# A change to a kernel

A Trainium2 kernel in raw Bass. Each change is traced through the code before it is run; then its result is given, and at the end why.

## The inputs

From the reference program:

~~~python
D_MODEL = 1024
BATCH = 1
SEQ = 512
DEPTH = 1
CHUNK = 64
BAND_CHUNKS = 9
ATTN_HEADS = 8
HEAD_DIM = 64
ATTN_WIDTH = ATTN_HEADS * HEAD_DIM
POOL_WINDOWS = (2, 4, 8, 16)
POOL_GROUPS = len(POOL_WINDOWS)
POOL_WIDTH = D_MODEL // 2
POOL_GROUP_DIM = POOL_WIDTH // POOL_GROUPS
MAX_REL_DIST = 256
N_REL = 2 * MAX_REL_DIST + 1
D_FF = 2816
CONV_WIDTH = 3
N_BRANCH = 2
IN_WIDTH = 3 * ATTN_WIDTH + POOL_WIDTH + N_BRANCH * D_MODEL
EPS = 1e-6
D_MIX = D_MODEL
D_PLE = 256
DA = D_MIX // 2
HA = 4
DA_V = DA // HA
DA_QK = DA_V // 2
DB = D_MIX - DA
HB = 16
DB_H = DB // HB
D_IN = 3 * DA + 3 * DB
GRID_W = 64
WIN_R = 8
WIN_C = 16
Q_COLS = 16
K_COLS = 32
ROPE_THETA = 10000.0
Q_BLOCK = 128
NEG = -1e30
N_GROUPS = 4
EXPERTS_PER_GROUP = 8
N_EXPERTS = N_GROUPS * EXPERTS_PER_GROUP
TOP_K = 2
D_EXPERT = 512
MOE_BLOCK = 128
_drawn_inputs = setup_inputs
def setup_inputs(seed=0):
    out = dict(first_inputs(seed))
    for name, value in second_inputs(seed + 1).items():
        if name != "x":
            out[name + "_2"] = value
    return out
def setup_inputs(seed=0):
    import zlib
    import numpy as np
    out = dict(_drawn_inputs(seed))
    spreads = {}
    factors = {'b_gate': 7.363,
     'rel_bias': 3.162,
     'conv_b': 3.314,
     'g_mix_2': 3.873,
     'g_qa_2': 4.955,
     'g_ka_2': 4.646,
     'lam_q1_2': 3.019,
     'g_sub_2': 5.012,
     'g_qb_2': 8.0,
     'g_kb_2': 8.0,
     'rpb_2': 5.716,
     'g_ffn_2': 3.219,
     'g_plg_2': 32.985,
     'g_ple_2': 35.725}
    for name, (base, spread) in spreads.items():
        noise = np.random.default_rng([zlib.crc32(name.encode()), seed]).standard_normal(out[name].shape)
        drawn = base * np.exp(spread * noise) if base else spread * noise
        out[name] = __import__('jax').numpy.asarray(drawn.astype(out[name].dtype))
    for name, factor in factors.items():
        out[name] = (out[name] * factor).astype(out[name].dtype)
    return out
~~~

## The kernel

This version passes the check below. Parts that the changes do not touch are left out, as marked.

~~~python
from collections import deque
from contextlib import ExitStack
import numpy as np
import concourse.bass as bass
from concourse import mybir
F32 = mybir.dt.float32
F32R = mybir.dt.float32r
I32 = mybir.dt.int32
ACT = mybir.ActivationFunctionType
ALU = mybir.AluOpType
AX = mybir.AxisListType.X
NTOK, D = 512, 1024
TT, KD = 4, 8
# ... lines 14 to 20 stand in the diff
A0 = 14336
NATILE = 6
NS_MOE = 7
NS_ONCE = 5
NE = 32
NPAIR = NE // 2
C = 64
EPS = 1e-6
# ... lines 29 to 44 left out
BIG = {"mix_post": 0, "ffn_post": 1024, "ple": 2048}
for _i, _n in enumerate(("mix_pre", "ffn_pre", "mix2", "ffn2", "plg")):
    BIG[_n] = 3072 + NROWS + 1024 * _i
# ... lines 48 to 61 left out
def unit_order():
    keys = [("in", i) for i in range(8)]
    for i in range(4):
        keys += [("ap", i), ("ga", i), ("gb", i)] if i else [("ga", 0), ("ap", 0), ("gb", 0)]
    keys += [("wo", i) for i in range(4)]
    for us, ds in ffn_order():
        for u in us:
            keys += [("uv", u), ("ug", u)]
        keys += [("dn", d) for d in ds]
# ... lines 71 to 81 stand in the diff
    return keys, ndense
def stagger(count, steps, gap=3):
# ... lines 84 to 89 left out
        self.filled, self.emptied, self.at, self.turn = [0] * 8, [0] * 8, {}, 0
    def put(self, key, banks=range(8), counted=True):
        b = banks[self.turn % len(banks)]
        self.turn += 1
        self.at[key] = (b, self.filled[b], self.emptied[b])
        self.filled[b] += counted
        self.emptied[b] += 1
class Steps:
    def __init__(self, sem):
        self.sem, self.n = sem, 0
    def mark(self, ins):
        ins.then_inc(self.sem, 1)
        self.n += 1
def build(nc, x_d, wd, w1_d, w3_d, w2_d, cols_d, rows_d, cst_d, wr_d, wpg_d, pT_d, tb_d, nb_d, out_d):
    with ExitStack() as ctx:
        def sb(name, shape, dt=F32):
            return ctx.enter_context(nc.sbuf_tensor(name, shape, dt))
        def sem(name):
            return ctx.enter_context(nc.semaphore(name))
# ... lines 109 to 111 left out
        rowb = sb("rowb", [128, D])
# ... lines 113 to 117 left out
        with ExitStack() as s:
            junk = s.enter_context(nc.sbuf_tensor("junk", [128, 2, D], mybir.dt.bfloat16))
        spare = sb("spare", [128, D + 16])
        def overlay(name, o, *shape, dt=F32R):
            with ExitStack() as s:
                if o:
                    s.enter_context(nc.sbuf_tensor(name + "_before", [128, o], F32))
                return s.enter_context(nc.sbuf_tensor(name, [128, *shape], dt))
# ... lines 126 to 132 left out
        S = overlay("S", A0 + 8192, TT, 4 * C)
# ... lines 134 to 141 left out
        M = sb("M", [128, M_SZ])
# ... lines 143 to 154 left out
        def mem(o, *shape):
            n = int(np.prod(shape))
            assert o + n <= M_SZ, (o, shape)
            v = M[:, o:o + n]
            if len(shape) == 2:
                v = v.rearrange("p (a b) -> p a b", a=shape[0])
            if len(shape) == 3:
                v = v.rearrange("p (a b c) -> p a b c", a=shape[0], b=shape[1])
            return v
        def region(o, *shape):
            return mem(R0 + o, *shape)
        def area(o, *shape):
            return mem(A0 + o, *shape)
        o_st = [0]
        def stat(n=1):
            a = st[:, o_st[0]:o_st[0] + n]
            o_st[0] += n
            assert o_st[0] <= 1760
            return a
# ... lines 174 to 178 left out
        d_ident, d_cst, d_cols, d_wpg, d_rows, d_rowb, d_wr, d_pT = (
            sem(n) for n in ("d_ident", "d_cst", "d_cols", "d_wpg", "d_rows", "d_rowb", "d_wr", "d_pT"))
# ... lines 181 to 183 left out
        act_own, dve_own, pool_own = (Steps(sem(n)) for n in ("act_own", "dve_own", "pool_own"))
# ... lines 185 to 196 left out
            sem(n) for n in ("q_spread", "n_neg", "n_exp", "n_norm", "n_pv", "no_hi"))
        o_sq, o_ms, o_sqrt, o_norm, o_hi = (sem(n) for n in ("o_sq", "o_ms", "o_sqrt", "o_norm", "o_hi"))
# ... lines 199 to 205 stand in the diff
        for t in range(TT):
            if t == 2:
# ... lines 208 to 218 left out
        for hp, at in ((1, (4, 5, 6, 7)), (2, (8, 9, 10, 12)), (3, (16, 17, 18, 19))):
            weave_in(("q", hp), *at[:2])
            weave_in(("k", hp), *at[2:])
        for g, at in enumerate(((13, 14), (20, 21), (22, 23), (24, 25))):
# ... lines 223 to 269 left out
        for what in ("h0", "h1", "t0", "hv", "t1"):
# ... lines 271 to 326 left out
        for t in range(TT):
            for h in range(2):
                ps.put(("o2", t, h))
        for t in range(TT):
            for h in range(2):
# ... lines 332 to 345 stand in the diff
                return [("gx", g, kp) for kp in kps if g < NPAIR // 2]
# ... lines 347 to 353 stand in the diff
            MOE += steps_of(p, 0) + gather(0) + scatter(i - 2, 5) + steps_of(p, 1) + scatter(i - 2, 6, 7)
# ... lines 355 to 377 stand in the diff
        for n in range(4):
            for t in range(TT):
                ps.put(("pg", n, t))
        def claim(e, key):
            b, _, emptied = ps.at[key]
            if emptied:
                e.wait_ge(out_of[b], emptied)
            return bank[b], full[b]
        def filled(e, key):
            b, n, _ = ps.at[key]
            e.wait_ge(full[b], n + 1)
            return bank[b], out_of[b]
        def held(key):
            b = ps.at[key][0]
            return bank[b], out_of[b]
        def fills_of(key):
            return full[ps.at[key][0]]
        def taken(e, key):
            b, _, n = ps.at[key]
            e.wait_ge(out_of[b], n + 1)
        keys, NDENSE = unit_order()
        unit = {key: n for n, key in enumerate(keys)}
# ... lines 400 to 433 left out
        for what, *at in MOE:
# ... lines 435 to 441 stand in the diff
        for hp, i in enumerate((0, 3, 5, 6)):
# ... lines 443 to 453 left out
        for g, (_, u) in enumerate(QK):
# ... lines 455 to 459 left out
        for key in [("wo", 0), ("in2", 0), ("in2", 2), ("in2", 4)]:
# ... lines 461 to 477 left out
        def unit_ready(e, n):
            e.wait_ge(w_ready[slot_of[n]], 16 * (slot_round[n] + 1))
# ... lines 480 to 487 left out
        def split_act(e, n):
            hi, _ = split_bufs(n)
            unit_ready(e, n)
            e.activation(hi[:, :], slots[slot_of[n]], ACT.Copy).then_inc(split_hi_done, 1)
        def split_dve(e, n):
            hi, lo = split_bufs(n)
            e.wait_ge(split_hi_done, split_index(n) + 1)
            e.tensor_tensor(lo[:, :], slots[slot_of[n]], hi[:, :], ALU.subtract).then_inc(split_lo_done, 1)
# ... lines 496 to 500 left out
        def split_ready(e, key):
            e.wait_ge(split_lo_done, split_index(unit[key]) + 1)
# ... lines 503 to 513 left out
        NORM_ST = [[[stat(), stat(), stat()] for _ in range(TT)] for _ in range(5)]
        eps = con("eps")
# ... lines 516 to 519 left out
        def load_gain(e, R):
            o = BIG[GAIN_OF[R]]
            e.dma_start(GAIN[R][:, :], rows_d[:, o:o + D].to_broadcast([128, D])).then_inc(d_gain, 16)
        def norm_act(e, R, t, s):
            ss, sq, r = NORM_ST[R][t]
            if s == 0:
                if R == 0:
                    e.wait_ge(d_x[t], 16)
                    e.wait_ge(d_ident, 16)
                if R in (1, 2):
                    e.wait_ge(xadd, 4 * (R - 1) + t + 1)
                if R == 3:
                    taken(e, ("o2", t, 0))
                    taken(e, ("o2", t, 1))
                act_own.mark(e.activation(junk[:, 0, :], X[:, t, :], ACT.Square, accum_out=ss))
                e.wait_ge(act_own.sem, act_own.n)
                e.activation(sq, ss, ACT.Sqrt, scale=1.0 / D, bias=eps).then_inc(n_sqrt, 1)
            if s == 3 and R != 3:
                for h in range(2):
                    b, _ = filled(e, ("n", R, t, h))
                    e.activation(HTH[ht_place(t, h)], b[:, :].rearrange("p (k n) -> p k n", k=4), ACT.Copy).then_inc(n_hi, 1)
            if s == 3 and R == 3:
                b, empties = filled(e, ("n", 3, t, 0))
                e.activation(XNT[ht_place(t, 0)], b[:, :].rearrange("p (k n) -> p k n", k=4), ACT.Copy).then_inc(empties, 1)
        def norm_dve(e, R, t, s):
            ss, sq, r = NORM_ST[R][t]
# ... lines 546 to 556 left out
            if s == 4 and R != 3:
                for h in range(2):
                    b, empties = held(("n", R, t, h))
                    e.wait_ge(n_hi, 2 * (NORM_N[R] + t) + h + 1)
                    e.tensor_tensor(HTL[ht_place(t, h)], b[:, :].rearrange("p (k n) -> p k n", k=4), HTH[ht_place(t, h)],
                                    ALU.subtract).then_inc(empties, 1)
            if s == 3 and R == 3:
                b, empties = filled(e, ("n", 3, t, 1))
# ... lines 565 to 574 stand in the diff
            for h in range(2):
                b, fills = claim(e, ("n", R, t, h))
# ... lines 577 to 583 left out
        RES_ST = [[[stat(2), stat(), stat(), stat()] for _ in range(TT)] for _ in range(2)]
# ... lines 585 to 587 left out
        def res_act(e, Q, t, s):
            ss2, m1, sq, r = RES_ST[Q][t]
            if s == 0 and Q == 0:
                for h in range(2):
                    b, _ = filled(e, ("wo", t, h))
                    e.activation(junk[:, 1, h * 512:(h + 1) * 512], b[:, :], ACT.Square, accum_out=ss2[:, h:h + 1]).then_inc(r_sq, 1)
                e.wait_ge(r_sq, 2 * t + 2)
                act_own.mark(e.activation(m1, ss2[:, 1:2], ACT.Identity, scale=1.0 / D, bias=eps))
                e.wait_ge(act_own.sem, act_own.n)
                e.activation(sq, ss2[:, 0:1], ACT.Sqrt, scale=1.0 / D, bias=m1).then_inc(r_sqrt, 1)
            if s == 0 and Q == 1:
# ... lines 599 to 601 left out
                e.wait_ge(act_own.sem, act_own.n)
                e.activation(sq, ss2[:, 0:1], ACT.Sqrt, scale=1.0 / D, bias=eps).then_inc(r_sqrt, 1)
        def res_dve(e, Q, t, s):
            ss2, m1, sq, r = RES_ST[Q][t]
            tmp = res_tmp(Q, t)
            if s == 0 and Q == 0:
                e.wait_ge(d_rowb, 16)
# ... lines 609 to 613 left out
            if s == 0 and Q == 1:
                for h in range(2):
# ... lines 616 to 618 left out
                    e.tensor_tensor(FACC[:, t, at], b[:, :], FACC[:, t, at], ALU.add).then_inc(empties, 1)
                e.wait_ge(d_rowb, 32)
# ... lines 621 to 624 left out
                e.tensor_tensor(tmp, FACC[:, t, :], rowb[:, :], ALU.mult).then_inc(r_y, 1)
            if s == 1:
# ... lines 627 to 634 left out
                e.scalar_tensor_tensor(out=X[:, t, :], in0=tmp, scalar=r, in1=X[:, t, :], op0=ALU.mult,
                                       op1=ALU.add).then_inc(xadd, 1)
        def gemm3_T(e, key, n0, out, fills, hi, lo, k0=0):
# ... lines 638 to 680 left out
        def evac_act(e, dst, key, scale=None):
            b, empties = filled(e, key)
            e.activation(dst, b[:, :], ACT.Copy, **({} if scale is None else {"scale": scale})).then_inc(empties, 1)
        def evac_dve(e, dst, key, scale=None):
# ... lines 685 to 708 left out
        def load_row(e, name):
            o = BIG[name]
            e.dma_start(rowb[:, :], rows_d[:, o:o + D].to_broadcast([128, D])).then_inc(d_rowb, 16)
# ... lines 712 to 805 left out
        SUMS, pl = [spare[:, 0:528], rowb[:, 0:528]], spare[:, 528:1040]
# ... lines 807 to 848 left out
        def att_act(e):
            e.wait_ge(split_lo_done, NS)
            for i in range(len(ATT) + 3):
                if i < len(ATT):
# ... lines 853 to 857 left out
                    e.activation(P_BUF[i % 3][:, 0:nk], SC[i % 2][:, 0:nk], ACT.Exp, bias=nm,
                                 accum_out=rs).then_inc(a_exp, 1)
# ... lines 860 to 964 left out
        def gate_act(e):
# ... lines 966 to 970 left out
            for i in range(4):
                if i:
                    next_split_act(e, ("ap", i))
                for q, name in enumerate(("ga", "gb")):
                    for j in range(2):
# ... lines 976 to 979 left out
                        e.activation(gate_buf(i, q, j), b[:, :], ACT.Sigmoid,
                                     bias=col("b_gate", 8 * q + 2 * i + j)).then_inc(empties, 1)
# ... lines 982 to 1232 left out
        QK_ST = [[stat(8) for _ in range(3)] for x in range(8)]
        QB_ST = [[stat(64) for _ in range(3)] for G in (2, 3)]
# ... lines 1235 to 1276 left out
        def qk_act(e):
            for G in (0, 1, None):
                u = 4 if G is None else 2 * G
                next_split_act(e, ("in2", u))
                for n in range(TT + 1):
# ... lines 1282 to 1289 left out
                    if n and G is not None:
                        x = 4 * G + n - 1
                        ss, sq, r = QK_ST[x]
# ... lines 1293 to 1297 left out
        def qk_turn_act(e, x):
# ... lines 1299 to 1303 left out
            scale = (0.125, 1.0, gq, col("g_kb"))[G]
            e.activation(dst[:, :, t * 128:(t + 1) * 128], b[:, :].rearrange("p (k n) -> p k n", k=4), ACT.Copy,
                         scale=scale).then_inc(empties, 1)
# ... lines 1307 to 1339 left out
        def qk_scale_dve(e, x):
            G, t = x // 4, x % 4
            ss, sq, r = QK_ST[x]
# ... lines 1343 to 1413 left out
        def woven_dve(e, key):
# ... lines 1415 to 1417 left out
            ss = QB_ST[G - 2][0]
            e.tensor_reduce(ss[:, 16 * t:16 * t + 16], SQ[0].rearrange("p (h d) -> p h d", h=16), AX, ALU.add).then_inc(h_ms, 1)
        def qb_root_act(e, G):
            ss, sq, r = QB_ST[G - 2]
            e.wait_ge(h_ms, 4 * G + 4)
            e.activation(sq, ss, ACT.Sqrt, scale=1.0 / 32, bias=eps).then_inc(h_sqrt, 1)
        def qb_scale_dve(e, G):
            ss, sq, r = QB_ST[G - 2]
# ... lines 1426 to 1441 left out
        OA_ST = [stat(16) for _ in range(3)]
# ... lines 1443 to 1509 left out
        def oa_root_act(e, hs):
            ss, sd, r = OA_ST
# ... lines 1512 to 1514 left out
        def oa_scale_dve(e, n, hs):
            ss, sd, r = OA_ST
# ... lines 1517 to 1710 left out
        def nbr_exp_act(e, i):
# ... lines 1712 to 1715 left out
            for g in range(4):
                e.activation(N_P[i % 3][:, g, :], N_SC[i % 2][:, g, :], ACT.Exp, bias=nm[:, g:g + 1],
                             accum_out=rs[:, g:g + 1]).then_inc(n_exp, 1)
        def nbr_act(e):
            taken(e, ("do", 3))
            for i in range(len(NBR) + 3):
# ... lines 1722 to 1736 left out
                if i >= 3 and NBR[i - 3][1] == 3:
                    hg = NBR[i - 3][0]
                    e.wait_ge(n_pv, i - 2)
                    for jj in range(4):
                        b, _ = held(("no", hg))
                        e.activation(catR[0][:, 4 + hg, :, 16 * jj:16 * jj + 16],
                                     b[:, jj * 128:(jj + 1) * 128].rearrange("p (r c) -> p r c", c=16),
                                     ACT.Copy).then_inc(no_hi, 1)
                if 2 <= i <= len(NBR) + 1:
# ... lines 1746 to 1748 left out
                    for half in range(2):
                        b, empties = filled(e, ("nt", j, half))
                        e.activation(N_PT[j % 2][:, 4 * half:4 * half + 4, :], b[:, :].rearrange("p (g q) -> p g q", g=4),
                                     ACT.Copy).then_inc(empties, 1)
# ... lines 1753 to 1768 left out
        def nbr_dve(e):
            for i in range(len(NBR) + 3):
                if i < len(NBR):
                    nbr_score_dve(e, i)
                if 1 <= i <= len(NBR):
# ... lines 1774 to 1778 left out
                    e.tensor_tensor(P, P, rr.unsqueeze(2).to_broadcast([128, 4, 256]), ALU.mult).then_inc(n_norm, 1)
# ... lines 1780 to 1797 left out
        def out2_pe(e):
# ... lines 1799 to 1810 left out
                route_logits_pe(e, t)
# ... lines 1812 to 1823 stand in the diff
            e.tensor_tensor(dst, b[:, :], dst, ALU.add).then_inc(empties, 1)
        def out2_dve(e):
# ... lines 1826 to 1832 stand in the diff
                norm_dve(e, 3, t, s)
        def out2_pool(e):
# ... lines 1835 to 1846 stand in the diff
                if before == "nbr":
# ... lines 1848 to 1850 left out
                elif before == "out2":
                    filled(e, ("o2", 3, 1))
                elif before < NDENSE:
                    e.wait_ge(split_lo_done, before + 1)
# ... lines 1855 to 1860 stand in the diff
            a = rt_at[0][:, rt_at[1]:rt_at[1] + n]
# ... lines 1862 to 1867 left out
        GL = L[:, :, 0:4]
        gm, gt, gn, goh = rt4(4), rt4(4, 4), rt4(4), rt4(4, 4)
        prod, el, el2, s8, PRE = rt4(4, 32), rt4(4, 8), rt4(4, 8), rt4(4, 8), rt4(4, 32)
        m1, t1, n1, oh1 = rt4(4), rt4(4, 8), rt4(4), rt4(4, 8)
        m2, t2, n2, oh2 = rt4(4), rt4(4, 8), rt4(4), rt4(4, 8)
        mc, cm, nx = rt4(1), rt4(7), rt4(1)
        ge_, gs, gg = rt4(4, 4), rt4(4), rt4(4)
        df, e2_, wa, wb = rt4(4), rt4(4), rt4(4), rt4(4)
# ... lines 1876 to 1878 left out
        def per_token(a, n):
# ... lines 1880 to 1885 stand in the diff
            b, fills = claim(e, ("rl", t))
# ... lines 1887 to 1891 left out
        def route_pe(e):
            b, fills = claim(e, "rlt")
            for t in range(TT):
# ... lines 1895 to 1910 stand in the diff
            dve_own.mark(e.tensor_tensor(t, src, per_token(mx, n), ALU.is_equal))
            e.wait_ge(dve_own.sem, dve_own.n)
            dve_own.mark(e.scalar_tensor_tensor(out=t, in0=t, scalar=-100.0, in1=iota[:, 0:n].unsqueeze(1).to_broadcast([128, 4, n]),
                                                op0=ALU.mult, op1=ALU.add))
# ... lines 1915 to 1919 left out
        def route_dve(e):
# ... lines 1921 to 1945 left out
            for t in range(1, TT):
                e.wait_ge(dve_own.sem, dve_own.n)
                c = e.tensor_tensor(PRE[:, t, :], PRE[:, t - 1, :], SEL[:, t, :], ALU.add)
# ... lines 1949 to 1954 stand in the diff
            e.tensor_reduce(mc, b[:, 128:160], AX, ALU.max).then_inc(empties, 1)
# ... lines 1956 to 1961 stand in the diff
            e.wait_ge(dve_own.sem, dve_own.n)
            e.tensor_copy(nex_i[:, :], nx[0:1, :])
        def weights_act(e):
            e.wait_ge(rt_wexp_in, 1)
            e.activation(ge_, ge_, ACT.Exp).then_inc(rt_wexp, 1)
# ... lines 1967 to 1974 stand in the diff
            dve_own.mark(e.reciprocal(gg, gs))
            e.wait_ge(rt_wexp, 2)
            dve_own.mark(e.tensor_scalar(wa, e2_, 1.0, None, ALU.add))
            e.wait_ge(dve_own.sem, dve_own.n)
            dve_own.mark(e.reciprocal(wa, wa))
# ... lines 1980 to 1989 left out
            for t in range(TT):
                c = e.tensor_tensor(by_group(W32, t), w8[:, t, :].unsqueeze(1).to_broadcast([128, 4, 8]),
                                    goh[:, t, :].unsqueeze(2).to_broadcast([128, 4, 8]), ALU.mult)
            c.then_inc(rt_w32, 1)
        XET = [area(22528 + 2048 * i, 8, 256) for i in range(2)]
        Sw = area(9216, 4, 4 * C)
        SG = [area(19456 + 512 * i, 512) for i in range(2)]
# ... lines 1997 to 2005 stand in the diff
            return slots[slot_of[unit[key]]].rearrange("p (k n) -> p k n", k=k)
        def sc_done(e, p):
            filled(e, ("sc", scat_of[p], 3, 1))
        def moe_pe(e):
            for what, *at in MOE:
                if what == "gx":
                    gather_pe(e, *at)
                if what == "gs":
                    p, = at
                    b, fills = claim(e, ("gs", p))
                    e.wait_ge(m_sw, p // 2 + 1)
# ... lines 2017 to 2021 left out
                if what == "tu":
                    p, = at
                    b, fills = claim(e, ("tu", p))
                    taken(e, ("h3", p))
# ... lines 2026 to 2028 left out
                if what == "down":
# ... lines 2030 to 2037 stand in the diff
                e.wait_ge(n_keep_lo, 4)
            b, fills = claim(e, ("gx", g, kp))
            e.wait_ge(m_s, g + 1)
            for kk in range(2):
                k = 2 * kp + kk
# ... lines 2043 to 2082 left out
        def scatter_pe(e, i, t, h):
# ... lines 2084 to 2088 left out
            b, fills = claim(e, ("sc", i, t, h))
            for p in SCAT[i]:
                for q, Y in enumerate((YH, YL)):
# ... lines 2092 to 2110 stand in the diff
                    b, empties = filled(e, ("gx", g, kp))
                    if g >= 2:
                        filled(e, ("h3", 2 * g - 3))
                    e.activation(XET[g % 2][:, 2 * kp:2 * kp + 2, :].rearrange("p k n -> p (k n)"), b[:, :],
                                 ACT.Copy).then_inc(empties, 1)
# ... lines 2116 to 2121 left out
                if what == "down" and at[1] == 1:
                    p = at[0]
                    taken(e, ("gs", p))
                    if p >= 3:
                        sc_done(e, p - 3)
# ... lines 2127 to 2150 stand in the diff
                    e.tensor_scalar(ST[p % 6][:, :], b[:, :], 0.0, None, ALU.is_gt).then_inc(empties, 1)
                if what == "up" and at[0] == 3 and at[2] == 1:
# ... lines 2153 to 2164 left out
                if what == "down" and at[1] == 1:
                    p = at[0]
                    for h in range(2):
# ... lines 2168 to 2170 left out
                        e.scalar_tensor_tensor(out=YL[p % 3][cut], in0=b[:, :], scalar=WC[p], in1=YH[p % 3][cut], op0=ALU.mult,
                                               op1=ALU.subtract).then_inc(empties, 1)
                if what == "sc":
                    i, t, h = at
                    dst = X[:, t, h * 512:(h + 1) * 512]
# ... lines 2176 to 2186 stand in the diff
            else:
                filled(e, ("gx", g - 1, 3))
                e.wait_ge(m_sw, g)
            for t in range(TT):
# ... lines 2191 to 2210 stand in the diff
                    e.wait_ge(m_s, g + 1)
                    if g == 0:
                        e.wait_ge(rt_w32, 1)
                    else:
                        filled(e, ("gs", 2 * g - 1))
                    for t in range(TT):
# ... lines 2217 to 2230 stand in the diff
                first_loads_sp(e)
                for n in range(2, NDENSE - 2):
                    load_dense(e, n)
# ... lines 2234 to 2239 stand in the diff
                proj_pool(e)
                att_pool(e)
                gate_pool(e)
                wo_pool(e)
                ffn_pool(e)
                ffn_end_pool(e)
                qk_pool(e)
                dif_pool(e)
                nbr_pool(e)
                out2_pool(e)
                moe_pool(e)
            @block.scalar
            def _(e):
                pre_act(e)
                proj_act(e)
                att_act(e)
                gate_act(e)
                wo_act(e)
                ffn_act(e)
                ffn_end_act(e)
                qk_act(e)
                dif_act(e)
                nbr_act(e)
                out2_act(e)
                route_act(e)
                moe_act(e)
            @block.vector
            def _(e):
                pre_dve(e)
                proj_dve(e)
                att_dve(e)
                gate_dve(e)
                wo_dve(e)
                ffn_dve(e)
                ffn_end_dve(e)
                qk_dve(e)
                dif_dve(e)
                nbr_dve(e)
                out2_dve(e)
                route_dve(e)
                moe_dve(e)
            @block.tensor
            def _(e):
                pre_pe(e)
                proj_pe(e)
                att_pe(e)
                gate_pe(e)
                wo_pe(e)
                ffn_pe(e)
                qk_pe(e)
                dif_pe(e)
                nbr_pe(e)
                out2_pe(e)
                route_pe(e)
                moe_pe(e)
        overflow(nc, sem, nex_i, (w1_d, w3_d, w2_d), area, X, (XSH, XSL), OS, RK, W32, iota, col, bank, ident)
# ... lines 2296 to 2312 left out
        def end_act(e):
            for t, s in stagger(TT, 5, 2):
                if t == 3 and s == 0:
# ... lines 2316 to 2321 stand in the diff
                    split_act(e, unit["plg", n + 2])
                b, empties = filled(e, ("pg", n, t))
# ... lines 2324 to 2326 left out
        def end_dve(e):
            for t, s in stagger(TT, 5, 2):
                if t == 3 and s == 1:
# ... lines 2330 to 2335 stand in the diff
                cs, tmp = slice(n * 256, (n + 1) * 256), TMP[i % 3]
                taken(e, ("pg", n, t))
                dve_own.mark(e.tensor_tensor(tmp[:, 0:256], tmp[:, 0:256], PN[:, t, cs], ALU.mult))
# ... lines 2339 to 2344 stand in the diff
                    e.wait_ge(g_sum, i + 1)
                    e.dma_start(out_d[t * 128:(t + 1) * 128, n * 256:(n + 1) * 256],
                                TMP[i % 3][:, 256:512]).then_inc(d_out[i % 3], 16)
                for i in range(3):
                    e.wait_ge(d_out[i], 16 * len(range(i, 16, 3)))
            @block.scalar
            def _(e):
                end_act(e)
            @block.vector
            def _(e):
                end_dve(e)
            @block.tensor
            def _(e):
                end_pe(e)
def overflow(nc, sem, nex_i, w_d, area, X, XS, S, RK, W32, iota, col, bank, ident):
# ... lines 2360 to 2367 left out
        sem(n) for n in ("o_init", "o_load", "o_own", "o_sel", "o_gath", "o_xe", "o_hid", "o_silu", "o_hd", "o_turn", "o_hT",
                         "o_second", "o_y", "o_scat", "o_add"))
# ... lines 2370 to 2380 left out
    def round_dve(e):
# ... lines 2382 to 2396 left out
        e.tensor_tensor(Sw, S[:, :, :], wc.unsqueeze(2).to_broadcast([128, 4, C]), ALU.mult).then_inc(o_sel, 1)
# ... lines 2398 to 2405 left out
        for i, (t, h) in enumerate(PLACES):
            dst = X[:, t, h * 512:(h + 1) * 512]
            e.wait_ge(o_scat, i + 1)
            e.tensor_tensor(dst, bank[7][:, :], dst, ALU.add).then_inc(o_add, 1)
        e.wait_ge(o_add, len(PLACES))
    def round_act(e):
# ... lines 2412 to 2415 left out
        e.activation(SwT[0:C, :], bank[1][0:C, :], ACT.Copy).then_inc(o_xe, 1)
# ... lines 2417 to 2453 left out
        def _(e):
            e.memset(rnd, float(C)).then_inc(o_init, 1)
            e.wait_ge(o_init, 1)
# ... lines 2457 to 2461 left out
                def _(e):
                    e.memset(cnt, 0.0).then_inc(o_own, 1)
                    e.wait_ge(o_own, 1)
# ... lines 2465 to 2468 left out
                    def _(e):
                        round_sp(e, ei)
                    @block.scalar
                    def _(e):
                        round_act(e)
                    @block.vector
                    def _(e):
                        round_dve(e)
                    @block.tensor
                    def _(e):
                        round_pe(e)
# ... lines 2480 to 2482 left out
                def _(e):
                    e.tensor_scalar(rnd, rnd, float(C), None, ALU.add).then_inc(o_own, 1)
                    e.wait_ge(o_own, 1)
# ... lines 2486 to 2556 left out
def kernel(**inputs):
# ... lines 2558 to 2561 left out
    for name, a in _layout({k: np.asarray(v) for k, v in inputs.items()}).items():
        a = np.ascontiguousarray(a)
        arrays[f"in_{name}"] = a
        args.append(nc.dram_tensor(f"in_{name}", a.shape, mybir.dt.from_np(a.dtype), kind="ExternalInput").ap())
# ... lines 2566 to 2569 left out
~~~

## The check

Each version is built for the chip and then run in the instruction-level simulator with its race detector on. The run must end, and the outputs must be finite and agree with the reference within bounds. A version can fail by a data race, a semaphore race, a deadlock, NaN or inf, wrong values, a read of memory that it has not written, or a refusal by the build. The simulator fills memory that was never written with NaN and refuses most reads of bytes that still belong to an earlier tile.

## Change 1, to the kernel above

~~~diff
--- before.py
+++ after.py
@@ -14,7 +14,7 @@
 UNIT = 2048
 NS = 4
 NSPLIT = 3
-M_SZ = 42560
+M_SZ = 43072
 SPLIT0 = NS * UNIT
 HT0 = SPLIT0 + NSPLIT * 2 * UNIT
 R0 = HT0 + 8192
@@ -71,11 +71,10 @@
     keys += [("in2", i) for i in range(12)]
     keys += [("out2", i) for i in OUT2]
     ndense = len(keys)
+    keys.append(("ple", 0))
     for p in range(NPAIR + 1):
         if p < NPAIR:
             keys += [("e", w, e, kh) for w in (1, 3) for kh in range(2) for e in (2 * p, 2 * p + 1)]
-        if p == NPAIR:
-            keys.append(("ple", 0))
         if p:
             keys += [("e", 2, e, kh) for kh in range(2) for e in (2 * p - 2, 2 * p - 1)]
     keys += [("plg", i) for i in range(4)]
@@ -199,7 +198,9 @@
         rt_sel, rt_pre, rt_wexp_in, rt_wexp, rt_w32, rt_done = (
             sem(n) for n in ("rt_sel", "rt_pre", "rt_wexp_in", "rt_wexp", "rt_w32", "rt_done"))
         m_s, m_sw, m_yh = sem("m_s"), sem("m_sw"), sem("m_yh")
-        pl_sq, pl_ms, pl_sqrt = sem("pl_sq"), sem("pl_ms"), sem("pl_sqrt")
+        pl_sqrt, d_pn = sem("pl_sqrt"), sem("d_pn")
+        d_ple = [sem(f"d_ple{t}") for t in range(TT)]
+        ple_d = nc.dram_tensor("ple_raw", (NTOK, D), F32).ap()
         g_sig, g_sum = sem("g_sig"), sem("g_sum")
         ps = Psum()
         six = range(6)
@@ -332,14 +333,14 @@
                 ps.put(("n", 3, t, h))
         for t in range(TT):
             ps.put(("rl", t))
-        for key in ("rlt", "rk"):
+        for key in ("rlt", ("pl", 0, 0), ("pl", 0, 1), ("pl", 1, 0), "rk", ("pl", 1, 1), ("pl", 2, 0)):
             ps.put(key)
         def steps_of(p, n):
             return [[("up", 1, p, 0), ("up", 1, p, 1)], [("up", 3, p, 0), ("up", 3, p, 1)],
                     [("down", p - 1, 0), ("down", p - 1, 1)] if p else []][n]
         def scatter(k, *pieces):
             return [("sc", k, n // 2, n % 2) for n in pieces if k >= 0]
-        MOE = [("one_hot", 0)] + [("gx", 0, kp) for kp in range(4)]
+        MOE = [("one_hot", 0)] + [("gx", 0, kp) for kp in range(4)] + [("pl", 2, 1)]
         for i in range(NPAIR // 2):
             p, g = 2 * i, i + 1
             def gather(*kps):
@@ -347,7 +348,7 @@
             turned = [("gs", 2 * g), ("gs", 2 * g + 1)] if g < NPAIR // 2 else []
             nxt = [("one_hot", g + 1)] if g + 1 < NPAIR // 2 else []
             if i == 0:
-                MOE += steps_of(0, 0) + steps_of(0, 1) + [("gs", 0), ("gs", 1), ("one_hot", 1), ("tu", 0)]
+                MOE += steps_of(0, 0) + [("pl", 3, 0)] + steps_of(0, 1) + [("pl", 3, 1), ("gs", 0), ("gs", 1), ("one_hot", 1), ("tu", 0)]
                 MOE += steps_of(1, 0) + gather(0) + steps_of(1, 1) + gather(1) + steps_of(1, 2) + gather(2, 3) + turned
                 MOE += [("tu", 1)] + nxt
                 continue
@@ -355,23 +356,17 @@
             MOE += steps_of(p, 2) + gather(1) + [("tu", p)]
             MOE += steps_of(p + 1, 0) + scatter(i - 1, 0, 1) + gather(2) + steps_of(p + 1, 1) + gather(3) + scatter(i - 1, 2)
             MOE += steps_of(p + 1, 2) + scatter(i - 1, 3, 4) + turned + [("tu", p + 1)] + nxt
-            if g + 1 == NPAIR // 2:
-                MOE.append(("load_pT",))
-        MOE += [("ple",)] + scatter(6, 5, 6, 7) + scatter(7, *range(8)) + steps_of(NPAIR, 2) + scatter(8, *range(8))
+        MOE += scatter(6, 5, 6, 7) + scatter(7, *range(8)) + steps_of(NPAIR, 2) + scatter(8, *range(8))
         SCAT = [[2 * i, 2 * i + 1] for i in range(7)] + [[14], [15]]
         scat_of = {p: k for k, pairs in enumerate(SCAT) for p in pairs}
         for what, *at in MOE:
-            if what in ("gx", "gs", "tu", "sc"):
+            if what in ("gx", "gs", "tu", "sc", "pl"):
                 ps.put((what, *at))
             if what == "up" and at[2] == 0:
                 ps.put((f"h{at[0]}", at[1]))
             if what == "down" and at[1] == 0:
                 ps.put(("y2", at[0], 0))
                 ps.put(("y2", at[0], 1))
-            if what == "ple":
-                for t in range(TT):
-                    for h in range(2):
-                        ps.put(("pl", t, h))
         for t in range(TT):
             for h in range(2):
                 ps.put(("n", 4, t, h))
@@ -435,7 +430,7 @@
             if what in ("up", "down"):
                 for key in units_of(what, at):
                     leave(key)
-            if what == "ple":
+            if (what, *at) == ("pl", 3, 1):
                 leave(("ple", 0))
         assert len(slot_of) == len(keys)
         read_by, nused = {}, 0
@@ -565,10 +560,12 @@
                 e.tensor_copy(XNT[ht_place(t, 1)], b[:, :].rearrange("p (k n) -> p k n", k=4)).then_inc(empties, 1)
         def keep_act(e, t):
             e.wait_ge(n_scaled, 4 * 3 + t + 1)
-            filled(e, ("o2", 3, 1))
+            filled(e, ("o2a", 3, 1))
             e.activation(XSH[:, t, :], norm_xs(3, t), ACT.Copy).then_inc(n_keep_hi, 1)
-        def keep_pool(e, t):
+        def keep_dve(e, t):
             e.wait_ge(n_keep_hi, t + 1)
+            if t == 2:
+                filled(e, ("o2", 3, 1))
             e.tensor_tensor(XSL[:, t, :], norm_xs(3, t), XSH[:, t, :], ALU.subtract).then_inc(n_keep_lo, 1)
         def norm_pe(e, R, t):
             e.wait_ge(n_scaled, 4 * R + t + 1)
@@ -1812,12 +1809,13 @@
             norm_pe(e, 3, 3)
             for t in range(2, TT):
                 route_logits_pe(e, t)
-        NORM3 = [(0, 0), (0, 1), (1, 0), (1, 1), (0, 3), (2, 0), (2, 1), (1, 3), (3, 0), (2, 3), (3, 1), (3, 3)]
         def out2_act(e):
-            for t, s in NORM3:
-                norm_act(e, 3, t, s)
-            for t in range(TT):
-                keep_act(e, t)
+            for t, s in ((0, 0), (1, 0), (0, 3), (0, "keep"), (2, 0), (1, 3), (1, "keep"), (3, 0), (2, 3), (2, "keep"), (3, 3),
+                         (3, "keep")):
+                if s == "keep":
+                    keep_act(e, t)
+                else:
+                    norm_act(e, 3, t, s)
         def out2_add(e, name, t, h):
             dst = X[:, t, h * 512:(h + 1) * 512]
             b, empties = filled(e, (name, t, h))
@@ -1826,7 +1824,11 @@
             for t in range(TT):
                 for h in range(2):
                     taken(e, ("o2a", t, h))
-            for t, s in NORM3:
+            for t, s in ((0, 0), (0, 1), (1, 0), (1, 1), (0, 3), (0, "keep"), (2, 0), (2, 1), (1, 3), (1, "keep"), (3, 0), (2, 3),
+                         (3, 1), (3, 3), (2, "keep"), (3, "keep")):
+                if s == "keep":
+                    keep_dve(e, t)
+                    continue
                 if s == 0:
                     for h in range(2):
                         out2_add(e, "o2", t, h)
@@ -1835,12 +1837,12 @@
             taken(e, ("no", 3))
             e.wait_ge(n_pv, len(NBR))
             load_gain(e, 3)
-            for t in range(TT):
-                keep_pool(e, t)
+            for k in range(2):
+                e.dma_start(pT[k], pT_d[:, k, :]).then_inc(d_pT, 16)
             for h in range(2):
                 filled(e, ("n", 3, 3, h))
             e.wait_ge(n_keep_lo, TT)
-            load_row(e, "ple")
+            load_gain(e, 4)
         def expert_loads(e):
             for n in range(NDENSE, len(keys)):
                 before = slot_after[n]
@@ -1855,6 +1857,7 @@
                 else:
                     unit_read(e, keys[before])
                 e.dma_start(slots[slot_of[n]], source(keys[n])).then_inc(w_ready[slot_of[n]], 16)
+        pT = (mem(42560, 512), spare[:, 512:1024])
         rt_at = [area(26624, 1600), 0]
         def rt4(*shape):
             n = int(np.prod(shape))
@@ -1880,6 +1883,11 @@
             return a.unsqueeze(2).to_broadcast([128, 4, n])
         def by_group(v, t):
             return v[:, t, :].rearrange("p (g e) -> p g e", g=4)
+        def ple_loads(e):
+            filled(e, ("h3", NPAIR - 1))
+            for t in range(TT):
+                e.wait_ge(d_ple[t], 16)
+                e.dma_start(PN[:, t, :], ple_d[t * 128:(t + 1) * 128, :]).then_inc(d_pn, 16)
         def route_logits_pe(e, t):
             if t == 0:
                 e.wait_ge(d_wr, 16)
@@ -1895,16 +1903,25 @@
                 taken(e, ("rl", t))
                 m = e.transpose(b[:, t * 36:(t + 1) * 36], LT[0:36, t * 128:(t + 1) * 128], ident[0:36, 0:36])
             m.then_inc(fills, 1)
+            for at in ((0, 0), (0, 1), (1, 0)):
+                ple_pe(e, *at)
             b, fills = claim(e, "rk")
             e.wait_ge(rt_sel, 1)
             e.matmul(b[:, 0:128], con("tri"), flat(SEL), start=True, stop=False)
             e.wait_ge(rt_pre, 1)
             e.matmul(b[:, 32:128], con("ones"), flat(PRE[:, 0:3, :]), start=False, stop=True)
             e.matmul(b[:, 128:160], con("ones"), PRE[:, 3, :], start=True, stop=True).then_inc(fills, 1)
+            for at in ((1, 1), (2, 0)):
+                ple_pe(e, *at)
         def route_act(e):
             for t in range(TT):
                 b, empties = filled(e, ("rl", t))
                 e.activation(LT[0:36, t * 128:(t + 1) * 128], b[0:36, 0:128], ACT.Copy).then_inc(empties, 1)
+            for at in ((0, 0), (0, 1), (1, 0)):
+                ple_act(e, *at)
+            weights_act(e)
+            for at in ((1, 1), (2, 0)):
+                ple_act(e, *at)
         def first_max(e, src, n, mx, t, mn, oh):
             dve_own.mark(e.tensor_reduce(mx, src, AX, ALU.max))
             e.wait_ge(dve_own.sem, dve_own.n)
@@ -1949,6 +1966,8 @@
                 if t < 3:
                     dve_own.mark(c)
             c.then_inc(rt_pre, 1)
+            e.tensor_tensor(ge_, GL, per_token(gm, 4), ALU.subtract).then_inc(rt_wexp_in, 1)
+            e.tensor_tensor(df, m2, m1, ALU.subtract).then_inc(rt_wexp_in, 1)
             b, empties = filled(e, "rk")
             dve_own.mark(e.scalar_tensor_tensor(out=flat(RK), in0=b[:, 0:128], scalar=1.0, in1=flat(SEL), op0=ALU.add,
                                                 op1=ALU.mult))
@@ -1956,6 +1975,7 @@
             e.wait_ge(dve_own.sem, dve_own.n)
             e.tensor_scalar(flat(RK), flat(RK), -1.0, None, ALU.add).then_inc(rt_done, 1)
             taken(e, "rk")
+        def rounds_dve(e):
             dve_own.mark(e.tensor_scalar(cm, con("thr")[:, 0:7], mc, None, ALU.is_lt))
             e.wait_ge(dve_own.sem, dve_own.n)
             dve_own.mark(e.tensor_reduce(nx, cm, AX, ALU.add))
@@ -1967,8 +1987,6 @@
             e.wait_ge(rt_wexp_in, 2)
             e.activation(e2_, df, ACT.Exp).then_inc(rt_wexp, 1)
         def weights_dve(e):
-            e.tensor_tensor(ge_, GL, per_token(gm, 4), ALU.subtract).then_inc(rt_wexp_in, 1)
-            e.tensor_tensor(df, m2, m1, ALU.subtract).then_inc(rt_wexp_in, 1)
             e.wait_ge(rt_wexp, 1)
             dve_own.mark(e.tensor_reduce(gs, ge_, AX, ALU.add))
             e.wait_ge(dve_own.sem, dve_own.n)
@@ -1997,9 +2015,10 @@
         HD = [area(20480 + 512 * i, 512) for i in range(2)]
         hT = [area(21504 + 512 * i, 512) for i in range(2)]
         WC = [stat() for _ in range(NPAIR)]
-        pT = area(8192, 2, 512)
+        STAGE = [area(o, 1024) for o in (12288, 10240, 11264, 12288)]
+        PLE_ROW = area(3072, 1024)
         PN = area(22528, 4, 1024)
-        PL_ST = [[stat(2), stat(), stat(), stat(), stat()] for _ in range(TT)]
+        PL_ST = [[stat(), stat(), stat()] for _ in range(TT)]
         def by_expert(v, t):
             return v[:, t, :].rearrange("p (e s) -> p e s", e=4)
         def unit_w(key, k):
@@ -2030,8 +2049,8 @@
                     down_pe(e, *at)
                 if what == "sc":
                     scatter_pe(e, *at)
-                if what == "ple":
-                    ple_pe(e)
+                if what == "pl":
+                    ple_pe(e, *at)
         def gather_pe(e, g, kp):
             if (g, kp) == (0, 0):
                 e.wait_ge(n_keep_hi, 4)
@@ -2092,19 +2111,30 @@
                     m = e.matmul(b[:, :], ST[p % 6][:, t * 128:(t + 1) * 128], Y[p % 3][:, h * 512:(h + 1) * 512],
                                  start=(p == SCAT[i][0] and q == 0), stop=(p == SCAT[i][-1] and q == 1))
             m.then_inc(fills, 1)
-        def ple_pe(e):
-            unit_ready(e, unit["ple", 0])
-            e.wait_ge(d_pT, 16)
+        def ple_pe(e, t, h):
+            if t == h == 0:
+                unit_ready(e, unit["ple", 0])
+                e.wait_ge(d_pT, 32)
             w = unit_w(("ple", 0), 2)
-            for t in range(TT):
-                for h in range(2):
-                    b, fills = claim(e, ("pl", t, h))
-                    for k in range(2):
-                        m = e.matmul(b[:, :], pT[:, k, t * 128:(t + 1) * 128], w[:, k, h * 512:(h + 1) * 512],
-                                     start=(k == 0), stop=(k == 1))
-                    m.then_inc(fills, 1)
+            b, fills = claim(e, ("pl", t, h))
+            for k in range(2):
+                m = e.matmul(b[:, :], pT[k][:, t * 128:(t + 1) * 128], w[:, k, h * 512:(h + 1) * 512], start=(k == 0), stop=(k == 1))
+            m.then_inc(fills, 1)
+        def ple_act(e, t, h):
+            b, empties = filled(e, ("pl", t, h))
+            if t == h == 0:
+                filled(e, ("o2", 3, 1))
+            if t == 1 and h == 0:
+                for n in range(TT):
+                    filled(e, ("rl", n))
+            if t == 3 and h == 0:
+                e.wait_ge(d_ple[0], 16)
+            e.activation(STAGE[t][:, h * 512:(h + 1) * 512], b[:, :], ACT.Copy).then_inc(empties, 1)
+        def ple_pool(e, t):
+            for h in range(2):
+                taken(e, ("pl", t, h))
+            e.dma_start(ple_d[t * 128:(t + 1) * 128, :], STAGE[t]).then_inc(d_ple[t], 16)
         def moe_act(e):
-            weights_act(e)
             for what, *at in MOE:
                 if what == "gx":
                     g, kp = at
@@ -2127,24 +2157,20 @@
                     for h in range(2):
                         b, _ = filled(e, ("y2", p, h))
                         e.activation(YH[p % 3][:, h * 512:(h + 1) * 512], b[:, :], ACT.Copy, scale=WC[p]).then_inc(m_yh, 1)
-                if what == "ple":
-                    for t in range(TT):
-                        ss2, ss, ms, sq, r = PL_ST[t]
-                        for h in range(2):
-                            b, _ = filled(e, ("pl", t, h))
-                            e.activation(junk[:, 0, h * 512:(h + 1) * 512], b[:, :], ACT.Square,
-                                         accum_out=ss2[:, h:h + 1]).then_inc(pl_sq, 1)
-                        e.wait_ge(pl_ms, t + 1)
-                        e.activation(sq, ms, ACT.Sqrt).then_inc(pl_sqrt, 1)
+                if what == "pl":
+                    ple_act(e, *at)
         def moe_dve(e):
             for what, *at in MOE:
                 if what == "one_hot":
                     one_hot_dve(e, *at)
                     if at[0] == 0:
                         weights_dve(e)
+                        rounds_dve(e)
                 if what == "gs":
                     p, = at
                     b, empties = filled(e, ("gs", p))
+                    if p in (0, 2, 4):
+                        e.wait_ge(d_ple[1 + p // 2], 16)
                     e.tensor_reduce(WC[p], b[:, :], AX, ALU.add)
                     if p >= 6:
                         sc_done(e, p - 6)
@@ -2176,11 +2202,6 @@
                     b, empties = filled(e, ("sc", i, t, h))
                     taken(e, ("sc", i - 1, t, h) if i else ("o2", t, h))
                     e.tensor_tensor(dst, b[:, :], dst, ALU.add).then_inc(empties, 1)
-                if what == "ple":
-                    e.wait_ge(d_rowb, 48)
-                    filled(e, ("h3", NPAIR - 1))
-                    for t in range(TT):
-                        ple_dve(e, t)
         def one_hot_dve(e, g):
             if g == 0:
                 e.wait_ge(rt_done, 1)
@@ -2191,20 +2212,9 @@
                 a = e.tensor_tensor(by_expert(S, t), iota.unsqueeze(1).to_broadcast([128, 4, C]),
                                     RK[:, t, 4 * g:4 * g + 4].unsqueeze(2).to_broadcast([128, 4, C]), ALU.is_equal)
             a.then_inc(m_s, 1)
-        def ple_dve(e, t):
-            ss2, ss, ms, sq, r = PL_ST[t]
-            e.wait_ge(pl_sq, 2 * t + 2)
-            dve_own.mark(e.tensor_tensor(ss, ss2[:, 0:1], ss2[:, 1:2], ALU.add))
-            e.wait_ge(dve_own.sem, dve_own.n)
-            e.tensor_scalar(ms, ss, 1.0 / D, EPS, ALU.mult, ALU.add).then_inc(pl_ms, 1)
-            e.wait_ge(pl_sqrt, t + 1)
-            dve_own.mark(e.reciprocal(r, sq))
-            e.wait_ge(dve_own.sem, dve_own.n)
-            for h in range(2):
-                b, empties = held(("pl", t, h))
-                e.scalar_tensor_tensor(out=PN[:, t, h * 512:(h + 1) * 512], in0=b[:, :], scalar=r,
-                                       in1=rowb[:, h * 512:(h + 1) * 512], op0=ALU.mult, op1=ALU.mult).then_inc(empties, 1)
         def moe_pool(e):
+            for t in range(2):
+                ple_pool(e, t)
             for what, *at in MOE:
                 if what == "one_hot":
                     g, = at
@@ -2217,14 +2227,8 @@
                         a = e.tensor_tensor(by_expert(Sw, t), by_expert(S, t),
                                             W32[:, t, 4 * g:4 * g + 4].unsqueeze(2).to_broadcast([128, 4, C]), ALU.mult)
                     a.then_inc(m_sw, 1)
-                if what == "ple":
-                    taken(e, ("pl", 3, 0))
-                    taken(e, ("pl", 3, 1))
-                    load_gain(e, 4)
-                if what == "load_pT":
-                    filled(e, ("gx", 7, 3))
-                    e.wait_ge(m_sw, 8)
-                    e.dma_start(pT, pT_d).then_inc(d_pT, 16)
+                if what == "pl" and at[1] == 1:
+                    ple_pool(e, at[0])
         with nc.Block() as block:
             @block.sync
             def _(e):
@@ -2234,6 +2238,7 @@
                 dif_sp(e)
                 nbr_sp(e)
                 expert_loads(e)
+                ple_loads(e)
             @block.gpsimd
             def _(e):
                 first_loads_pool(e)
@@ -2316,6 +2321,11 @@
                     split_act(e, unit["plg", 0])
                 norm_act(e, 4, t, s)
             split_act(e, unit["plg", 1])
+            for t in range(TT):
+                ss, sq, r = PL_ST[t]
+                act_own.mark(e.activation(junk[:, 0, :], PN[:, t, :], ACT.Square, accum_out=ss))
+                e.wait_ge(act_own.sem, act_own.n)
+                e.activation(sq, ss, ACT.Sqrt, scale=1.0 / D, bias=eps).then_inc(pl_sqrt, 1)
             for i, (n, t) in enumerate(OUT):
                 if t == 3 and n < 2:
                     unit_read(e, ("plg", n))
@@ -2330,6 +2340,14 @@
                     split_dve(e, unit["plg", 0])
                 norm_dve(e, 4, t, s)
             split_dve(e, unit["plg", 1])
+            e.wait_ge(d_rowb, 48)
+            for t in range(TT):
+                ss, sq, r = PL_ST[t]
+                e.wait_ge(pl_sqrt, t + 1)
+                dve_own.mark(e.reciprocal(r, sq))
+                e.wait_ge(dve_own.sem, dve_own.n)
+                dve_own.mark(e.scalar_tensor_tensor(out=PN[:, t, :], in0=PN[:, t, :], scalar=r, in1=PLE_ROW, op0=ALU.mult,
+                                                    op1=ALU.mult))
             for i, (n, t) in enumerate(OUT):
                 if t == 3 and n < 2:
                     split_dve(e, unit["plg", n + 2])
@@ -2339,6 +2357,10 @@
                 e.wait_ge(dve_own.sem, dve_own.n)
                 e.tensor_tensor(tmp[:, 256:512], tmp[:, 0:256], X[:, t, cs], ALU.add).then_inc(g_sum, 1)
         with nc.Block() as block:
+            @block.gpsimd
+            def _(e):
+                o = BIG["ple"]
+                e.dma_start(PLE_ROW, rows_d[:, o:o + D].to_broadcast([128, D])).then_inc(d_rowb, 16)
             @block.sync
             def _(e):
                 for i, (n, t) in enumerate(OUT):
~~~

### Trace

**1. Inventory, in diff order.**
- `M_SZ` 42560 → 43072.
- Unit `("ple", 0)` now leads the expert keys.
- `pl_sq`, `pl_ms` go; `d_pn`, `d_ple[0..3]` and DRAM tensor `ple_raw` arrive.
- `pl` PSUM keys move among `rlt`/`rk` and early `MOE`; `load_pT` and `ple` steps go; the slot of `("ple", 0)` is left at `("pl", 3, 1)`.
- `keep_act` waits on `o2a`; `keep_pool` becomes `keep_dve`; `out2_act` and `out2_dve` orders are rewritten.
- `out2_pool` loads `pT` twice and `load_gain(e, 4)` replaces `load_row`.
- `pT` is `mem(42560, 512)` plus `spare[:, 512:1024]`.
- `ple_loads` copies `ple_d` to `PN` on SP.
- Route code interleaves `ple_pe`/`ple_act`; `weights_act` and the `rt_wexp_in` increments move earlier; `rounds_dve` is split off.
- `STAGE`, `PLE_ROW` and a smaller `PL_ST` appear; `ple_dve` goes.
- `ple_pe`, `ple_act`, `ple_pool` work per piece; `gs` 0, 2, 4 wait on `d_ple[1..3]`.
- `end_act`/`end_dve` normalise `PN`; a gpsimd block loads `PLE_ROW`.

**2. Space for `pT`.** 42560 + 512 = 43072, so the `mem` assertion holds exactly. SBUF grows by 2048 bytes per partition; the allocations of X, columns and constants are left out, so the total cannot be formed. `junk` is released before `spare` is allocated, so they appear to share bytes: `junk[:, 1, :]` is 2048 bytes, the same as `spare[:, 512:1024]`. The printed later users, `norm_act` and `end_act`, write only `junk[:, 0, :]`, which is `spare[:, 0:512]`. Printed writers of half 1 are in `res_act`, long before `n_pv` finishes. No collision is printed.

**3. `pT` count.** Two DMAs each add 16 to `d_pT`; PE waits for 32, the full total of both. An intermediate value cannot pass that wait.

**4. Does the new out2 order deadlock?** ACT runs (0,0), (1,0), (0,3), keep 0, (2,0), and so on. DVE runs (0,0), (0,1), (1,0), (1,1), (0,3), keep 0, (2,0). ACT keep 0 needs `n_scaled` 13, which DVE (0,1) gives, and `o2a`, already consumed. DVE keep 0 needs `n_keep_hi` 1, which ACT gives without needing DVE (2,0). Last trip: DVE (3,1) needs ACT (3,0), whose adds come from DVE (3,0). ACT keep 3 needs `n_scaled` 16 from (3,1), and DVE keep 3 follows. No cycle. The placement of `XSH` and `XSL` against the `o2` operands is in lines left out.

**5. Does the route order deadlock?** PE: `rlt`, pl00, pl01, pl10, `rk`, pl11, pl20. ACT consumes pl00, pl01, pl10, then `weights_act`, which needs `rt_wexp_in` 1 and 2. DVE gives both before it waits for `rk`, so `weights_act` is never behind `rk`. PSUM puts follow the same order. pl21 comes after the four `gx` on both PE and ACT. Pool issues `ple_pool(0)` and `(1)` after ACT has emptied those keys, none of which waits on Pool's `m_sw`. It drains.

**6. STAGE reuse.** `STAGE[0]` and `STAGE[3]` are both at 12288. Before pl30, ACT does `e.wait_ge(d_ple[0], 16)`, so tile 0's store has finished reading. The waits at gs 0, 2, 4 are on `d_ple[1]`, `[2]`, `[3]`, guarding 10240, 11264 and 12288 before the `ST` writes that follow; the `ST` offsets are left out but this pairing fits. Sw occupies 9216 to 10240 and ends below `STAGE[1]`.

**7. Weight slot.** `("ple", 0)` is loaded first and left at pl31. Between, `steps_of(0, 0)` and `steps_of(0, 1)` run their units over the other three of `NS = 4` slots, at two units per step. That leaves room to progress.

**8. `load_gain(e, 4)`.** It takes the place of `load_row(e, "ple")`, behind the same `n_keep_lo` wait. Where `GAIN[4]` lies is left out. `d_rowb` still reaches 48: the third increment is now the `PLE_ROW` load, and `end_dve` waits for 48 before reading it.

**9. The DRAM round trip, store to load.** `ple_pool(t)` waits `taken` for both halves, stores `STAGE[t]`, then adds 16 to `d_ple[t]`. `ple_loads` does `e.wait_ge(d_ple[t], 16)` before reading those rows. Ordered. `PN` at 22528 to 26624 is exactly `XET[0]` and `XET[1]`; SP first does `filled(e, ("h3", NPAIR - 1))`, which places the load after the last up matmuls of pair 15. Ordered too.

**10. The other side: who waits for the loads into `PN`?** Each of the four loads ends in `.then_inc(d_pn, 16)`, so `d_pn` climbs to 64. The first reader is `end_act`: after `split_act(e, unit["plg", 1])` comes directly `e.activation(junk[:, 0, :], PN[:, t, :], ACT.Square, accum_out=ss)`. There is no wait on `d_pn` between. `end_dve` waits on `d_rowb` and `pl_sqrt`, then reads and overwrites `PN`. `d_pn` is a new name, so unchanged omitted lines cannot wait on it, and the added lines hold only its creation and the increments.

**11. Could something else order it?** The old code wrote `PN` with VectorE instructions inside the MoE block, so engine order and the block's end covered it. The new writer is an SP DMA issued as the last thing in the block. SP passing that point means only that the DMA was issued. The Trainium skill's DMA page says the ordering a kernel author has is the completion semaphore at its full count, and data may land later than anything the issuing engine does next. The `plg` loads complete through `w_ready`, but they are separate DMAs, issued before the loads into `PN`, so that wait does not cover `PN`. `filled(h3, 15)` precedes issue, not landing. The overflow section and `norm_act` take time but add no printed edge on `d_pn`.

**12. Remaining pieces.** DVE's in-place `PN` product is marked on `dve_own`, and the next `dve_own` wait covers the later `tmp * PN`. ACT's read precedes DVE's write through `pl_sqrt`. These internal edges hold; only the DMA edge is missing.

**13. Weighing.** The missing edge is present on every schedule: four DMA writes to SBUF `PN` and ACT reads of the same bytes, unordered by any semaphore. Values may well be right if the loads land early, but the race detector judges order. Hidden placements (`XSH`, `GAIN[4]`, SBUF total) are lesser risks without printed evidence. The forecast is a data race on `PN`, unless the end of the block also waits for outstanding DMAs.

Verdict before the run: it fails with a data race (chance of passing: 10 in 100).

### Result

The version failed with a data race.

~~~text
RaceCondition: Single-core race (core 0)
READ(M) without proper synchronization with prior op WRITE(M) that updates d_pn to 16, but this READ only waited on d_pn >= 0. The prior op is SDMA packets on HWDGE queue of SP (qSPDynamicHW) engines 0,1,2,3,4,5,6,7,8,9,10,11,12,13,14,15 (#281 on engine 0).
Prior Instruction I-618 :  SP DMACopy wait:S[d_ple0]>=16 out=[dt.float32@M_set+36864:[[43072, 128], [1, 1024]]] in=[dt.float32@ple_raw_set:[[1024, 128], [1, 1024]]] queue=qSPDynamicHW mode=Copy oob_is_err=True cce_op=AluOpType.bypass single_packet=False ant_dge_precooked=True  update:S[d_pn]+=16
Current Instruction I-13578 : ACT Activation out=[dt.bfloat16@junk_set:[[2048, 128], [1, 1024]], dt.float32@st_set+1373:[[1760, 128], [1, 1]]] in=[dt.float32@M_set+36864:[[43072, 128], [1, 1024]], 0, 1, 0] func=ActivationFunctionType.Square  update:S[act_own]++1
~~~

## Trying a fix

Step 10 found this. I-618 is a `ple_loads` DMA into `PN` that raises `d_pn`; I-13578 is the ACT Square in `end_act`, with `d_pn >= 0`. The repair is a wait before that first reader for 64, the full total of the four loads sharing `d_pn`.

~~~diff
--- before.py
+++ after.py
@@ -2322,4 +2322,5 @@
                 norm_act(e, 4, t, s)
             split_act(e, unit["plg", 1])
+            e.wait_ge(d_pn, 16 * TT)
             for t in range(TT):
                 ss, sq, r = PL_ST[t]
~~~

Only the full total of four increments of 16 passes the wait, so all rows of `PN` have landed before ACT reads. DVE waits on `pl_sqrt`, which ACT raises later, so its reads and writes follow too. SP waits for nothing that ACT gives in this last block, so no deadlock appears. Risks remain behind the old fault: `PLE_ROW` against tiles placed in left-out lines such as `TMP`, and the values after the early gain load. Chance of passing: 83 in 100.

The patched version passed the check.

The run confirms that the wait for 64 closes the race on `PN` and that no second fault shows; the patched version was not run on a chip. The patch cures the fault and takes back no part of the change; a wait at the end of `ple_loads` would be another place (not run). The forecast's "SP waits for nothing that ACT gives in this last block" holds only for direct waits: SP waits for `g_sum`, raised by VectorE after it has waited for ACT's `pl_sqrt`. No cycle follows, because SP issues the four loads in an earlier block.

## Why change 1 failed

The deciding rule is from the Trainium skill's DMA page: only the full completion count says that the data has landed. Before the change VectorE wrote `PN` in an earlier block, and the reader, VectorE as well, came only after that block's end; the issue of a DMA gives no such cover. By that page a chip has no ordering here either, so stale `PN` could be read. Much work precedes the read and may hide it in a given run (not run).

The trace in hindsight. Step 10 decided it, and step 11 rightly excluded the `plg` loads and the SP issue order as substitutes. Step 11 credits engine order with part of the old cover; by the Trainium skill's VectorE page, program order on that engine alone does not make a read after a write safe. Step 7 is unsupported: it counts the expert units over `NS = 4` slots, although the constants also hold `NS_MOE = 7`, and the lines that assign the slots are left out. The result settles step 13's doubt whether the block's end waits for outstanding DMAs: for the checker it gives no edge on `d_pn`. The space total of step 2 is settled as well, since the version was built and run. Steps 4, 6 and 8 rested on left-out placements of `XSH`, `ST` and `GAIN[4]`; the patched version leaves them as they were and passed. Step 12 said more than the printed lines show: its edge for the last `PN` tile rests on the left-out order of `OUT`, because the next printed `dve_own` wait stands after the first `tmp` times `PN` product. The patched version passed with these lines unchanged, so the checker found no race there. No second fault was named.

To carry over. When a buffer's writer changes from a compute engine to a DMA, look for a wait on that DMA's semaphore at its full count before the first reader, on the reader's engine or on one that the reader is ordered after, even when the reader is in a later block; here the increments of `d_pn`, which no line waited on, ordered nothing.
